# A change to a kernel

A Trainium2 kernel in Tile. Each change is traced through the code before it is run; then its result is given, and at the end why.

## The inputs

From the reference program:

~~~python
D_MODEL = 1024
BATCH = 1
SEQ = 512
DEPTH = 2
GRID_W = 64
CTX_LEN = 256
N_EVEN = (DEPTH + 1) // 2
N_ODD = DEPTH // 2
MLA_HEADS = 8
MLA_Q_RANK = 384
MLA_KV_RANK = 256
MLA_NOPE = 64
MLA_ROPE = 32
MLA_V = 64
MLA_QK = MLA_NOPE + MLA_ROPE
GQA_HEADS = 8
GQA_KV_HEADS = 2
GQA_DIM = 64
EVEN_SPLITS = (MLA_Q_RANK, MLA_KV_RANK, MLA_ROPE, GQA_HEADS * GQA_DIM,
               GQA_KV_HEADS * GQA_DIM, GQA_KV_HEADS * GQA_DIM)
EVEN_IN = sum(EVEN_SPLITS)
EVEN_MIX = MLA_HEADS * MLA_V + GQA_HEADS * GQA_DIM
MLSTM_HEADS = 8
MLSTM_QK = 64
MLSTM_V = 128
MLSTM_CONV = 3
MLSTM_CHUNK = 64
ODD_SPLITS = (2 * MLSTM_HEADS * MLSTM_QK, MLSTM_HEADS * MLSTM_V, MLSTM_HEADS * MLSTM_V, 4 * MLSTM_HEADS)
ODD_IN = sum(ODD_SPLITS)
D_FF = 2816
FFN_CONV = 3
Q_BLOCK = 128
ROPE_THETA = 10000.0
EPS = 1e-6
CHUNK = 64
N_A_LAYERS = DEPTH // 2
N_B_LAYERS = DEPTH - N_A_LAYERS
D_RNN = D_MODEL
N_LRU_BLOCKS = 8
LRU_BLOCK = D_RNN // N_LRU_BLOCKS
CONV_WIDTH = 4
LRU_C = 8.0
N_HEADS = 8
def setup_inputs(seed=0):
    out = dict(first_inputs(seed))
    for name, value in second_inputs(seed + 1).items():
        if name != "x":
            out[name + "_2"] = value
    return out
def setup_inputs(seed=0):
    import zlib
    import numpy as np
    out = dict(_drawn_inputs(seed))
    spreads = {}
    factors = {'norm1_g': 3.262,
     'ffn_conv_b': 7.068,
     'mla_qa_g': 8.0,
     'mla_kva_g': 7.062,
     'mla_q_g': 8.0,
     'mla_k_g': 8.0,
     'gqa_q_g': 8.0,
     'gqa_k_g': 8.0,
     'ml_conv_b': 7.579,
     'ml_out_g': 2.991,
     'ffn1_norm_2': 4.966,
     'ffn2_norm_2': 5.804,
     'mix_norm_2': 3.497,
     'rec_b_a_2': 8.0,
     'rec_b_x_2': 8.0,
     'kv_norm_2': 4.44,
     'k_norm_2': 8.0,
     'q_norm_2': 8.0,
     'lambda_q1_2': 6.787,
     'lambda_q2_2': 12.041,
     'sub_norm_2': 131.707}
    for name, (base, spread) in spreads.items():
        noise = np.random.default_rng([zlib.crc32(name.encode()), seed]).standard_normal(out[name].shape)
        drawn = base * np.exp(spread * noise) if base else spread * noise
        out[name] = __import__('jax').numpy.asarray(drawn.astype(out[name].dtype))
    for name, factor in factors.items():
        out[name] = (out[name] * factor).astype(out[name].dtype)
    return out
~~~

## The kernel

This version passes the check below. Parts that the changes do not touch are left out, as marked.

~~~python
import math
from contextlib import ExitStack
import numpy as np
import concourse.bacc as _bacc
import concourse.bass as bass
import concourse.tile as tile
from concourse import mybir
from concourse.bass_utils import run_bass_kernel_spmd
from concourse.masks import make_identity
F32 = mybir.dt.float32
F32R = mybir.dt.float32r
AF = mybir.ActivationFunctionType
# ... lines 13 to 15 left out
DRAM = bass.MemoryType.DRAM
P = 128
D = 1024
NK = 8
T = 512
TC = 256
TT = T + TC
# ... lines 23 to 28 stand in the diff
    ("norm2_g", 16), ("ffn_conv_b", 44), ("ml_conv_w", 24), ("ml_conv_b", 8), ("ml_out_g", 8),
    ("mla_qa_g", 3), ("mla_kva_g", 2),
    ("ffn_conv_w", 132),
    ("ffn1_norm_2", 16), ("ffn2_norm_2", 16), ("mix_norm_2", 16), ("rec_conv_w_2", 32),
    ("rec_conv_b_2", 8), ("rec_b_a_2", 8), ("rec_b_x_2", 8), ("rec_lambda_2", 8),
    ("kv_norm_2", 8), ("sub_norm_2", 1),
)
def colblock(w, c0, n=P):
    return w[:, c0:c0 + n].rearrange("(k p) n -> p k n", p=P)
class Stream:
# ... lines 39 to 42 left out
    def add(self, key, ap, raw=False):
        self.req.append((key, ap, raw))
# ... lines 45 to 47 left out
        t = self.pool.tile([P, 1024], F32, tag="ws", bufs=self.nst, name=f"ws{j}")
# ... lines 49 to 51 left out
    def _split(self, j):
# ... lines 53 to 59 left out
        self.nc.scalar.activation(h[:, :n], t[:, :n], AF.Copy)
        self.nc.vector.tensor_tensor(l[:, :n], t[:, :n], h[:, :n], ALU.subtract)
# ... lines 62 to 79 left out
    def get(self, key, held=0):
        i = self.i
        assert self.req[i][0] == key, (self.req[i][0], key)
        self.i += 1
        self.advance(i, held)
        return self.hl.pop(i)
class Kernel:
    def __init__(self, tc, I, es):
        self.tc, self.nc, self.I, self.es = tc, tc.nc, I, es
        nc = self.nc
        self.cp = es.enter_context(tc.tile_pool(name="cp", bufs=1))
        self.wp = es.enter_context(tc.tile_pool(name="wp", bufs=1))
# ... lines 92 to 98 left out
        self.ws = Stream(nc, self.wp, 3, 4)
        self.ada_plan, self.ada_run = [], []
    def nm(self, s="t"):
        self.uid += 1
        return f"{s}_{self.uid}"
# ... lines 104 to 107 left out
    def psum(self, **bufs):
        if self.psx is not None:
            self.psx.close()
        self.psx = ExitStack()
        self.ps = self.psx.enter_context(self.tc.tile_pool(name=self.nm("ps"), bufs=1, space=PSUM))
        self.pbufs = bufs or dict(E=1, M=2)
    def bank(self, tag):
        p, n = (self.ps2, 2) if tag == "D" else (self.ps, self.pbufs[tag])
        return p.tile([P, 2, 512] if tag in "DET" else [P, 512], F32, tag=tag, bufs=n, name=self.nm(tag))
    def dbl(self):
        self.nd += 1
        return self.bank("E" if "E" in self.pbufs and self.nd % 3 == 0 else "D")
    def mps(self):
        return self.bank("M")
    def tmp(self, n, dt=F32, tag=None, bufs=2):
        return self.tp.tile([P, n], dt, tag=tag or f"t{n}", bufs=bufs, name=self.nm("t"))
    def consts(self):
        nc, cp = self.nc, self.cp
        self.ident = cp.tile([P, P], F32, name="ident")
        make_identity(nc, self.ident)
        self.ones = cp.tile([P, P], F32, name="ones")
# ... lines 129 to 131 left out
    def vectors(self):
# ... lines 133 to 136 left out
        row = P
        o = 0
        for name, n in VECS:
# ... lines 140 to 146 left out
            while done < n:
                if row == P:
                    i = len(groups)
                    if i < 2:
                        rt = self.tmp(TT, tag="diag", bufs=1) if i else self.tmp(TT, tag="ca", bufs=3)
                    c = max(i - 1, 0) * P
                    groups.append([rt[:, c:c + P], o + done, 0])
                    row = 0
                m = min(n - done, P - row)
                io = groups[-1][0][row:row + m, :], rows[done:done + m, :]
                if len(groups) == 1:
                    self.nc.sync.dma_start(*io)
                else:
                    self.vlate.append(io)
                row += m
                done += m
                groups[-1][2] = row
            o += n
    def vcols(self, first):
        nc = self.nc
        for t, c0, n in self.vgroups[:1] if first else self.vgroups[1:]:
            q = self.mps()
            nc.tensor.transpose(q[:, :n], t[:n, :], self.ident[:n, :n])
# ... lines 170 to 173 left out
    def mm3(self, out, w, k, x, sl, start, stop, nk):
# ... lines 175 to 180 left out
    def split(self, hi, lo, src, eng="v", scale=None):
        nc = self.nc
        if scale is None:
            nc.scalar.activation(hi, src, AF.Copy)
            (nc.vector if eng == "v" else nc.gpsimd).tensor_tensor(lo, src, hi, ALU.subtract)
        else:
            nc.scalar.activation(hi, src, AF.Copy, scale=scale)
            nc.vector.scalar_tensor_tensor(lo, src, scale, hi.bitcast(F32), ALU.mult, ALU.subtract)
    def fm(self, outs, w, x, nk=NK, k0=0, kw=0, first=True, last=True):
        nc = self.nc
        wh, wl = w
        xh, xl = x
        for k in range(nk):
            a = first and k == 0
            z = last and k == nk - 1
            for o, s in outs:
                nc.tensor.matmul(o, wh[:, kw + k], xh[:, k0 + k, s], start=a, stop=False)
            for o, s in outs:
# ... lines 199 to 204 stand in the diff
            nc.scalar.activation(acc, x, AF.Square)
            return
        t = self.tmp(T, tag="sq")
        nt = x.shape[-1]
        nc.scalar.activation(t[:, :nt], x, AF.Square)
        (nc.vector if last else nc.gpsimd).tensor_tensor(acc, acc, t[:, :nt], ALU.add)
    def rcols(self, acc, nt, eps=EPS, dim=D):
        nc = self.nc
        q = self.mps()
        for t in range(nt):
            nc.tensor.matmul(q[:, 2 * t:2 * t + 2], acc[:, t * P:(t + 1) * P], self.ones[:, :2],
                             start=True, stop=True)
        m = self.tmp(8, tag="rc")
        nc.vector.tensor_scalar(m[:, :nt], q[:, :2 * nt].rearrange("p (t u) -> p t u", u=2)[:, :, 0],
                                1.0 / dim, eps, ALU.mult, ALU.add)
        r = self.tmp(8, tag="rr", bufs=4)
        nc.gpsimd.tensor_tensor(r[:, :nt], m[:, :nt], self.mhalf[:, :nt], ALU.pow)
        return r
    def diag(self, r, nt):
        d = self.tmp(TT, tag="diag", bufs=1)
        dv = d[:, :nt * P].rearrange("p (t q) -> p t q", q=P)
        self.nc.vector.tensor_tensor(dv, self.ident.unsqueeze(1).to_broadcast([P, nt, P]),
                                     r[:, :nt].unsqueeze(2).to_broadcast([P, nt, P]), ALU.mult)
        return d
    def rbcast(self, d, nt, out):
        q = self.mps()
        self.nc.tensor.matmul(q[:, :nt * P], self.ones, d[:, :nt * P], start=True, stop=True)
        self.nc.scalar.activation(out, q[:, :nt * P], AF.Copy)
# ... lines 233 to 238 left out
    def deferred(self, gname, g0, eps=EPS):
# ... lines 240 to 242 left out
        d.eps = eps
        d.acc = self.p512.tile([P, T], F32, tag="acc", bufs=1, name=self.nm("acc"))
        d.rB = None
        return d
    def feed(self, d, n, stats=True):
        g = self.v(d.g[0], d.g[1] + n)
        self.split(d.x[0][:, n], d.x[1][:, n], self.xT[:, n], scale=g)
        if stats:
            self.sq_acc(d.acc, self.xT[:, n], n, n == NK - 1)
    def stat1(self, d):
        if getattr(d, "r", None) is not None:
            d.dg = self.diag(d.r, 4)
            return
        d.r = self.rcols(d.acc, 4, d.eps)
        d.dg = self.diag(d.r, 4)
    def stat2(self, d):
        d.rB = self.p512.tile([P, T], F32, tag="rB", bufs=1, name=self.nm("rB"))
        self.rbcast(d.dg, 4, d.rB)
    def plan_swiglu(self, key, wg, wu, wd):
        for gi, (m0, nm) in enumerate(GROUPS):
            for m in range(m0, m0 + nm):
                self.ws.add((key, "g", m), colblock(wg, m * P))
                self.ws.add((key, "u", m), colblock(wu, m * P))
# ... lines 266 to 268 left out
    def plan_down(self, key, gi, wd):
        m0, nm = GROUPS[gi]
        for n in range(NK):
            self.ws.add((key, "d", gi, n), colblock(wd[m0 * P:(m0 + nm) * P], n * P))
    def down512(self, key, gi, hs, scale, on_x=None):
        nc = self.nc
        m0, nm = GROUPS[gi]
        for n in range(NK):
            wh, wl = self.ws.get((key, "d", gi, n))
            q = self.mps()
# ... lines 279 to 283 left out
            x = self.xT[:, n]
# ... lines 285 to 292 left out
    def swiglu(self, key, d, on_x):
        nc = self.nc
        hs = {}
        sl = slice(0, T)
        for gi, (m0, nm) in enumerate(GROUPS):
            for m in range(m0, m0 + nm):
                q = self.dbl()
                w = self.ws.get((key, "g", m))
                self.fm([(q[:, 0], sl)], w, d.x)
                if d.rB is None:
                    self.stat1(d)
                w = self.ws.get((key, "u", m))
                self.fm([(q[:, 1], sl)], w, d.x)
                if d.rB is None:
                    self.stat2(d)
                a, b = self.tmp(T, tag="ta"), self.tmp(T, tag="tb")
                nc.vector.tensor_tensor(a, q[:, 0], d.rB, ALU.mult)
                nc.scalar.activation(a, a, AF.Silu)
                nc.vector.tensor_tensor(b, q[:, 1], d.rB, ALU.mult)
                nc.gpsimd.tensor_tensor(b, a, b, ALU.mult)
                hs[m] = self.htiles()
                self.split(hs[m][0], hs[m][1], b)
# ... lines 315 to 324 stand in the diff
        for j in range(nreq):
            if j in hooks:
                hooks[j]()
            wh, wl = self.ws.get((key, j))
            kc = wh.shape[1]
            for kk in range(kc):
                k = j * kc + kk
                a, z = k == 0, (j == nreq - 1 and kk == kc - 1)
                for t, o in zip(tiles, outs):
                    s = slice(t * P, (t + 1) * P)
                    nc.tensor.matmul(o, xh[:, off + k, s], wh[:, kk], start=a, stop=False)
                    nc.tensor.matmul(o, xh[:, off + k, s], wl[:, kk], start=False, stop=False)
                    nc.tensor.matmul(o, xl[:, off + k, s], wh[:, kk], start=False, stop=z)
            self.ada(ada)
    def plan_nat(self, key, w, c0, n, kc, hooks={}, ada=0):
        nk = w.shape[0] // P
        for j in range(nk // kc):
# ... lines 342 to 344 left out
            self.plan_ada(ada)
    def rec_consts(self):
        nc, cp = self.nc, self.cp
        lam = self.v("rec_lambda_2", 0, 8)
        t = [cp.tile([P, 8], F32, name=f"rcst{i}") for i in range(6)]
        y, w, s, s2, acc, e = t
# ... lines 351 to 358 left out
        nc.vector.memset(acc, 1.0 / 17)
        for k in (15, 13, 11, 9, 7, 5, 3, 1):
            nc.vector.tensor_tensor(acc, acc, s2, ALU.mult)
            nc.vector.tensor_scalar(acc, acc, 1.0 / k, None, ALU.add)
        nc.vector.tensor_tensor(acc, acc, s, ALU.mult)
        nc.vector.tensor_scalar(y, y, 0.0, None, ALU.max)
        nc.vector.scalar_tensor_tensor(acc, acc, 2.0, y, ALU.mult, ALU.add)
        nc.vector.tensor_scalar(w, acc, 4.0, None, ALU.mult)
        nc.vector.tensor_scalar(s, acc, -8.0, None, ALU.mult)
        self.sp4, self.sp8 = w, s
    def plan_rec(self):
        I, ws = self.I, self.ws
        w = I["rec_w_in_2"][0]
        wa, wx = I["rec_w_a_2"][0], I["rec_w_x_2"][0]
        def blk(m):
            ws.add(("ra", m), wa[m].unsqueeze(1))
            ws.add(("rx", m), wx[m].unsqueeze(1))
# ... lines 376 to 409 left out
    def rec(self, d, on_x):
# ... lines 411 to 427 left out
        for m in range(NK):
# ... lines 429 to 440 left out
            cw = [self.v("rec_conv_w_2", 8 * j + m) for j in range(4)]
# ... lines 442 to 448 left out
        A = p5.tile([P, NK, T], F32, tag="al", bufs=2, name="A")
# ... lines 450 to 488 left out
    def rope_loads(self, pool, cname, sname, n, nt, name):
        C = pool.tile([P, nt, n], F32, name=name + "C")
# ... lines 491 to 494 left out
    def rope_gain(self, tabs, gain, blocks):
        nc = self.nc
        C, S = tabs
        nt, n = C.shape[1], C.shape[2]
# ... lines 499 to 508 left out
    def rope(self, out, src, C, S, blocks, tag, out2=None):
# ... lines 510 to 521 left out
    def headms(self, src, h, n, ss, tag="sq", bufs=2):
        nc = self.nc
        t = self.tmp(h * n, tag=tag, bufs=bufs)
        nc.scalar.activation(t, src, AF.Square)
        nc.vector.tensor_reduce(ss, t.rearrange("p (h n) -> p h n", n=n), AX.X, ALU.add)
    def powm(self, out, src, scale, bias, n):
        nc = self.nc
        m = self.tmp(32, tag="pw")
        nc.vector.tensor_scalar(m[:, :n], src, scale, bias, ALU.mult, ALU.add)
        nc.gpsimd.tensor_tensor(out, m[:, :n], self.mhalf[:, :n], ALU.pow)
    def plan_kv(self):
        I = self.I
# ... lines 534 to 537 left out
    def four(self):
        a, b = self.dbl(), self.dbl()
        return [a[:, 0], a[:, 1], b[:, 0], b[:, 1]]
    def kv(self, d):
        nc, I = self.nc, self.I
# ... lines 543 to 546 left out
        C, S = self.rope_tables(kp, "rope2_c", "rope2_s", gk, 64, 4, 1, "kr2")
        for h in range(2):
# ... lines 549 to 552 left out
            for t in range(4):
                v = kp.tile([P, 512], F32, tag="vn", bufs=2, name=self.nm("vn"))
                nc.scalar.activation(v, o[t], AF.Copy, scale=d.r[:, t:t + 1])
                nc.gpsimd.dma_start(self.Vd[t * P:(t + 1) * P, h * 512:(h + 1) * 512], v)
        for h in range(2):
            o = self.four()
            self.nat(("wk", h), 4, d.x, range(4), o)
            for t in range(4):
                kn = kp.tile([P, 512], F32, tag="kn", bufs=2, name=self.nm("kn"))
                nc.scalar.activation(kn, o[t], AF.Copy, scale=d.r[:, t:t + 1])
# ... lines 563 to 565 left out
                self.powm(r, ss, 1.0 / 64, EPS, 8)
                ko = kp.tile([P, 8, 64], F32, tag="ko", bufs=2, name=self.nm("ko"))
                self.rope(ko, kn.rearrange("p (h n) -> p h n", n=64), C[:, t], S[:, t], 1, "ta")
                nc.vector.tensor_tensor(ko, ko, r.unsqueeze(2).to_broadcast([P, 8, 64]), ALU.mult)
                for u in range(2):
                    nc.gpsimd.dma_start(self.Kd[t * P:(t + 1) * P, h * 8:(h + 1) * 8, u, :], ko)
# ... lines 572 to 585 stand in the diff
        b = cp.tile([P, 2], F32, name="lamb")
        nc.vector.memset(b, math.e)
        nc.gpsimd.tensor_tensor(e, b, e, ALU.pow)
# ... lines 589 to 619 stand in the diff
        es, ap = self.pool("ap", "right")
        Q = p5.tile([P, 8, 4, P], F32, tag="al", bufs=2, name="dfQ")
        sc = ap.tile([P, 4, 16], F32, name="qsc")
        m = self.tmp(T, tag="tb")[0:1, :P + 64]
        nc.vector.memset(m, 0.0)
        nc.vector.memset(m[:, 0:64], 1.0)
# ... lines 626 to 629 left out
        def load_v(h):
            V[h] = ap.tile([P, 4, P], F32, tag="dv", bufs=2, name=self.nm("dv"))
# ... lines 632 to 639 left out
        C, S = self.rope_tables(ap, "rope2_c", "rope2_s", gq, 64, 4, 1, "qr2")
# ... lines 641 to 644 left out
        def qsq(h, t):
            st[t]["qsq"] = sq = self.tmp(T, tag="sq")
            nc.scalar.activation(sq.rearrange("p (h n) -> p h n", n=P), Q[:, h * 4:h * 4 + 4, t], AF.Square)
        def qnorm(h, t):
# ... lines 649 to 653 left out
            a, b = (self.tmp(T, tag=n).rearrange("p (h c n) -> p h c n", c=2, n=64) for n in ("tb", "ta"))
            for c in range(2):
                nc.vector.tensor_tensor(a[:, :, c], q[:, :, c], C[:, t].unsqueeze(1).to_broadcast([P, 4, 64]), ALU.mult)
                nc.vector.tensor_tensor(b[:, :, c].rearrange("p h (u e) -> p h u e", u=2),
                                        q[:, :, c].rearrange("p h (u e) -> p h u e", u=2)[:, :, ::-1],
                                        S[:, t].rearrange("p (u e) -> p u e", u=2).unsqueeze(1)
                                        .to_broadcast([P, 4, 2, 32]), ALU.mult)
# ... lines 661 to 667 left out
        U = [dict(W=(i + 1) * P) for h, i in units]
        def S_(u):
            h, i = units[u]
            W = U[u]["W"]
# ... lines 672 to 677 left out
        def X(u):
            h, i = units[u]
            d = U[u]
            W, q = d["W"], d.pop("s")
# ... lines 682 to 690 left out
        def R(u):
            z, W, e = U[u].pop("z"), U[u]["W"], U[u]["e"]
# ... lines 693 to 702 left out
        def Cp(u):
            W = U[u]["W"]
# ... lines 705 to 719 left out
        def piece(h, p, b):
            if p == 0:
                q = st[h]["q"] = ap.tile([P, 2, T], F32R, tag="qs", bufs=2, name=self.nm("qs"))
            for t in range(4):
                src = Q[:, h, t] if p == 0 else kn[h][:, t, p - 1].rearrange("p u e -> p (u e)")
# ... lines 725 to 748 left out
            nc.vector.tensor_reduce(ss[:, :4], st[h].pop("sq"), AX.X, ALU.add)
# ... lines 750 to 768 left out
        for h in range(2):
# ... lines 770 to 776 left out
            for t in range(4):
                q = Q[:, h * 4:h * 4 + 4, t]
                src = o[t].rearrange("p (h n) -> p h n", n=P)
# ... lines 780 to 790 left out
        self.psum(A=1, B=2, V=1)
# ... lines 792 to 800 left out
        self.pipeline(len(units), ((3, Cp), (1, preH), (8, last(n5h)), (0, X), (1, R), (1, preL), (8, last(n5l)),
# ... lines 802 to 804 left out
        self.psum()
        def evac(n, q):
            nc.vector.tensor_tensor(self.xT[:, n], q, self.xT[:, n], ALU.add)
# ... lines 808 to 811 left out
    def ada_consts(self):
        nc, cp = self.nc, self.cp
        self.S2 = cp.tile([P, 8, 2], F32, name="S2")
        for i, n in enumerate(("c", "c_ctx")):
            nc.scalar.activation(self.S2[:, :, i], self.v(n, 0, 8), AF.Silu)
        self.S4 = cp.tile([P, 8, 4], F32R, name="S4")
        self.split(self.S4[:, :, 0:2], self.S4[:, :, 2:4], self.S2)
        self.fold = cp.tile([4, 2], F32, name="fold")
        nc.vector.tensor_tensor(self.fold, self.ident[0:4, 0:2], self.ident[0:4, 2:4], ALU.add)
        self.A = [cp.tile([P, 48, 2], F32, name=f"ada{i}") for i in range(2)]
        self.pending = []
    def ada_jobs(self, *pieces):
        for p in pieces:
            for h in p[2:] or (0, 1):
                for j in range(4):
                    self.ada_plan.append((p[0], p[1], h, j))
                    self.ada_run.append((p[0], p[1], h, j))
    def plan_ada(self, n):
        for i in range(min(n, len(self.ada_plan))):
            layer, piece, h, j = self.ada_plan.pop(0)
            c0 = piece * D + h * 512
            w = self.I["ada_w"][layer]
            self.ws.add(("ada", layer, piece, h, j),
                        w[j * 2 * P:(j + 1) * 2 * P, c0:c0 + 512].rearrange("(k p) n -> p k n", p=P))
    def ada(self, n, flush=True):
        nc = self.nc
        for i in range(n):
# ... lines 839 to 846 stand in the diff
                k = 2 * j + kk
# ... lines 848 to 854 stand in the diff
                    self.ada_flush()
# ... lines 856 to 862 stand in the diff
            b = self.v("ada_b", layer * 48 + i, 4)
            nc.vector.tensor_tensor(self.A[layer][:, i:i + 4], q[:, 0:8].rearrange("p (j u) -> p j u", u=2),
                                    b.unsqueeze(2).to_broadcast([P, 4, 2]), ALU.add)
        self.pending = []
    def mod(self, layer, piece, n, who):
        i = piece * 8 + n
        return self.A[layer][:, i, who:who + 1]
    def scale_cols(self, layer, piece, gname, name):
        t = self.cp.tile([P, 8, 2], F32, name=name)
        g = self.v(gname, layer * 8, 8).unsqueeze(2).to_broadcast([P, 8, 2])
        self.nc.vector.scalar_tensor_tensor(t, self.A[layer][:, piece * 8:piece * 8 + 8], 1.0, g, ALU.add, ALU.mult)
        return t
    def parts(self, ctx):
        r = [(0, slice(0, T), self.xT)]
        if ctx:
            r.append((1, slice(T, TT), self.cT))
        return r
    def mod_sq(self, acc, n, ctx):
        nc = self.nc
        for who, s, x in self.parts(ctx):
            if n == 0:
                nc.scalar.activation(acc[:, s], x[:, n], AF.Square)
            else:
                w = s.stop - s.start
# ... lines 887 to 929 stand in the diff
        nc.scalar.activation(out, src, AF.Identity, bias=b, scale=w[1])
        nc.vector.scalar_tensor_tensor(out[:, 1:n], src[:, 0:n - 1], w[0], out[:, 1:n], ALU.mult, ALU.add)
        nc.vector.scalar_tensor_tensor(out[:, 0:n - 1], src[:, 1:n], w[2], out[:, 0:n - 1], ALU.mult, ALU.add)
    def cffn(self, layer, x, ctx, on_x):
        nc = self.nc
        hs = {}
        lat, cs = slice(0, T), slice(T, TT)
        W = TT if ctx else T
        key = ("cf", layer)
# ... lines 939 to 969 stand in the diff
            q = self.dbl()
            outs = [(q[:, 0], slice(0, T))]
            if ctx:
                outs.append((q[:, 1, :TC], slice(T, TT)))
            for k in range(nm):
                for i, (w, h) in enumerate(((wh, 0), (wh, 1), (wl, 0))):
                    for o, s in outs:
                        nc.tensor.matmul(o, w[:, k], hs[m0 + k][h][:, s], start=k == 0 and i == 0,
                                         stop=k == nm - 1 and i == 2)
            for (who, s, xt), (o, _) in zip(self.parts(ctx), outs):
                nc.vector.scalar_tensor_tensor(xt[:, n], o, self.mod(layer, 5, n, who), xt[:, n], ALU.mult, ALU.add)
            if gi == 3:
                on_x(n)
    def x_tile(self, t):
        I = self.I
        return I["x"][0, t * P:(t + 1) * P, :] if t < 4 else I["ctx"][0, (t - 4) * P:(t - 3) * P, :]
    def plan_start(self):
        self.ada_jobs((0, 1, 0), (0, 0, 0), (0, 1, 1), (0, 0, 1), (0, 2), (0, 4), (0, 3))
        self.plan_ada(8)
    def start(self, x, raw, pool):
# ... lines 990 to 993 left out
        def sq(t):
            h = raw[:, t].rearrange("p (u n) -> p u n", u=2)
            s0, s1 = self.tmp(T, tag="sq"), self.tmp(T, tag="ta")
            nc.scalar.activation(s0, h[:, 0], AF.Square, accum_out=ss[:, t, 0:1])
# ... lines 998 to 1002 left out
        def tr(t):
            nc.vector.tensor_scalar(raw[:, t], raw[:, t], r[:, t:t + 1], None, ALU.mult)
            q[t] = self.dbl().rearrange("p a b -> p (a b)")
            for n in range(NK):
                nc.tensor.transpose(q[t][:, n * P:(n + 1) * P], raw[:, t, n * P:(n + 1) * P], self.ident)
        def cp(t):
            if t % 2:
                nc.vector.tensor_copy(raw[:, t], q.pop(t))
            else:
                nc.scalar.activation(raw[:, t], q.pop(t), AF.Copy)
        self.pipeline(6, ((0, sq), (1, tr), (2, cp)))
        self.a10 = pool.tile([P, 8, 2], F32, name="a10")
        self.start_half(x, raw, 0)
    def start_half(self, x, raw, h):
        nc = self.nc
        self.ada(8, False)
        self.ada_flush()
# ... lines 1020 to 1022 left out
        ts = {}
# ... lines 1024 to 1030 left out
        def parts(i):
            self.split(x[0][:, 4 * h + i], x[1][:, 4 * h + i], ts.pop(i))
        self.pipeline(4, ((0, affine), (1, parts)))
    def plan_attn(self):
        I = self.I
        w = I["att_w_in"][0]
        for g, (c0, n) in enumerate(((672, 384), (1056, 384), (0, 384), (384, 288))):
            self.plan_nat(("ai", g), w, c0, n, 2, hooks={} if g else {2: lambda: self.plan_ada(8)},
                          ada=(0, 2, 2, 0)[g])
# ... lines 1040 to 1052 left out
    def pipeline(n, stages, tail=None):
        for u in range(n + max(l for l, _ in stages)):
            for lag, f in stages:
                if 0 <= u - lag < n:
                    f(u - lag)
            if tail is not None and u >= n:
                tail(u - n)
# ... lines 1060 to 1071 left out
    def attn(self):
        nc, I = self.nc, self.I
# ... lines 1074 to 1086 left out
        M = pM.tile([P, 6, 384], F32, name="rawM")
# ... lines 1088 to 1184 left out
        def prep_g(h, i, b):
# ... lines 1186 to 1194 left out
            t0, t1 = ((0, 4), None, (4, 6))[i]
# ... lines 1196 to 1235 left out
        def run(prep, scores, value, sc, c0):
# ... lines 1237 to 1239 left out
            U = [dict(W=768 if t < 4 else 256) for h, t in units]
# ... lines 1241 to 1320 left out
        Q = pN.tile([P, 6, 8, 96], F32, name="mq")
# ... lines 1322 to 1354 left out
        for t in range(6):
            b = self.dbl()
            s = slice(t * P, (t + 1) * P)
            for k in range(2):
                wh, wl = w[k][0][:, 0], w[k][1][:, 0]
                for i in range(2):
                    cs = slice(i * 512, (i + 1) * 512)
# ... lines 1362 to 1367 left out
            sq = self.tmp(512, tag="sq")
            nc.scalar.activation(sq[:, 0:32], kr, AF.Square, accum_out=sr[:, 0:1])
            sq = self.tmp(512, tag="sq")
# ... lines 1371 to 1398 left out
    def attn_out(self, esO, openx, px):
# ... lines 1400 to 1412 left out
        for n in range(NK):
            wh, wl = self.ws.get(("ao", n))
            q = self.dbl() if n else self.bank("D")
            outs = ((q[:, 0], slice(0, T)), (q[:, 1, :TC], slice(T, TT)))
# ... lines 1417 to 1436 left out
    def plan_mlstm(self, ada=()):
        I, ws = self.I, self.ws
        self.ada_jobs(*((1, p) for p in ada))
        w = I["ml_w_in"][0]
        ws.add(("mg",), colblock(w, 3072, 32))
        for c in (4, 5, 6, 7, 0, 1, 2, 3):
            ws.add(("mqk", c), colblock(w, c * P))
        for h in range(2):
            self.plan_nat(("mv", h), w, 1024 + h * 512, 512, 2, ada=2)
        for c in range(8):
            ws.add(("mo", c), colblock(w, 2048 + c * P))
        self.plan_wout("mw", I["ml_w_out"][0])
    def ml_gates(self, x, pg):
        nc, I = self.nc, self.I
# ... lines 1451 to 1461 left out
        bias = pg.tile([P, 2], F32, name="mgb")
# ... lines 1463 to 1473 left out
        nc.scalar.activation(e, e, AF.Ln, bias=1.0)
# ... lines 1475 to 1512 left out
    def ml_in(self, x, es7, on_x):
        nc, I = self.nc, self.I
# ... lines 1515 to 1519 left out
        self.od = self.dp.tile([8, P, T], F32, name="mod")
        lat, cs = slice(0, T), slice(T, TT)
        R4 = self.ml_gates(x, pg)
        for c in (4, 5, 6, 7, 0, 1, 2, 3):
            isk = c >= 4
            q = self.dbl()
            outs = [(q[:, 0], lat)] + ([(q[:, 1, :TC], cs)] if isk else [])
            self.fm(outs, self.ws.get(("mqk", c)), x)
            a = pg.tile([P, TT], F32, tag="mca", bufs=2, name=self.nm("mca"))
            cw = [self.v("ml_conv_w", j * 8 + c) for j in range(3)]
            cb = self.v("ml_conv_b", c)
            self.conv3(a[:, lat], q[:, 0], cw, cb, T)
            W = T
            if isk:
                self.conv3(a[:, cs], q[:, 1, :TC], cw, cb, TC)
                W = TT
# ... lines 1536 to 1556 left out
    def ml_heads(self, x, esi, pi, es7, on_x):
# ... lines 1558 to 1561 left out
        U = [dict(c=TC + P * j, Wf=TC + P * (j + 1), Wb=P * (4 - j) + TC) for h, j in units]
        def til(shape, tag, bufs, dt=F32, pool=None):
# ... lines 1564 to 1622 left out
        def M(u):
# ... lines 1624 to 1643 left out
        def Tr(u):
# ... lines 1645 to 1647 left out
            for t in range(6):
                src = f[:, t * P:(t + 1) * P] if t <= j + 2 else b[:, (t - j - 2) * P:(t - j - 1) * P]
# ... lines 1650 to 1678 left out
        def n5(h):
            st[h]["t"] = t = self.tmp(T, tag="tb")
            nc.vector.scalar_tensor_tensor(t, st[h].pop("f"), self.v("ml_out_g", h), st[h].pop("so"), ALU.mult, ALU.mult)
        def n6h(h):
            nc.scalar.activation(hl[0][:, h], st[h]["t"], AF.Copy)
        def n6l(h):
            nc.vector.tensor_tensor(hl[1][:, h], st[h].pop("t"), hl[0][:, h], ALU.subtract)
        def at(k, f, dh=0):
# ... lines 1687 to 1691 left out
        for c in range(8):
            q = self.dbl()[:, 0]
            w = self.ws.get(("mo", c))
# ... lines 1695 to 1699 left out
            self.fm([(q, slice(0, T))], w, x)
            v = self.tmp(T, tag="tb")
# ... lines 1702 to 1705 left out
        self.psum(T=1, V=1, B=1)
# ... lines 1707 to 1711 left out
        self.pipeline(len(units), ((3, CpA), (4, Ev), (-2, decay), (0, at(0, keysH, 1)), (0, at(1, queriesH, 1)),
                                   (10, last(n6h)), (5, last(n2)), (0, M), (0, at(1, keysL, 1)),
# ... lines 1714 to 1717 left out
        self.psum()
        def evac(n, q):
            nc.vector.scalar_tensor_tensor(self.xT[:, n], q, self.mod(1, 2, n, 0), self.xT[:, n], ALU.mult, ALU.add)
# ... lines 1721 to 1723 left out
        es.close()
        esp.close()
    def main(self, out):
        nc, tc, es, I = self.nc, self.tc, self.es, self.I
        f1, f2 = "ffn1_w_%s_2", "ffn2_w_%s_2"
        def plan_sw(key, f, layer):
# ... lines 1730 to 1743 stand in the diff
        plan_sw("b", f2, 0)
        self.plan_kv()
        plan_sw("c", f1, 1)
        self.plan_diff()
        plan_sw("d", f2, 1)
        self.vectors()
        esO = self.attn()
        def openx():
            self.px = es.enter_context(tc.tile_pool(name="px", bufs=1))
            self.xT = self.px.tile([P, NK, T], F32, name="xT")
            self.esc, pc = self.pool("pc", "left")
            self.cT = pc.tile([P, NK, TC], F32, name="cT")
            self.acc = pc.tile([P, TT], F32, name="accm")
        self.attn_out(esO, openx, lambda n: self.mod_sq(self.acc, n, True))
        es7, p7 = self.pool("p7b", "right")
# ... lines 1759 to 1768 stand in the diff
        self.p512 = es.enter_context(tc.tile_pool(name="p512", bufs=1))
        def ffn(f):
            eh, self.hp = self.pool(self.nm("hp"), "right")
            f()
            eh.close()
        x5 = self.acts512()
# ... lines 1775 to 1785 left out
        d5.acc = d4.acc
# ... lines 1787 to 1791 left out
        d5.r, d5.dg = d4.r, None
# ... lines 1793 to 1797 left out
        for t in range(4):
            for h in range(2):
                q = self.mps()
                for n in range(4):
                    nc.tensor.transpose(q[:, n * P:(n + 1) * P], self.xT[:, h * 4 + n, t * P:(t + 1) * P], self.ident)
                o = self.tmp(T, tag="ta" if h else "tb")
                if h:
                    nc.vector.tensor_copy(o, q)
                else:
# ... lines 1807 to 1835 stand in the diff
    a = ang.astype(np.float64)
    return np.cos(a).astype(np.float32), (np.sin(a) * sg).astype(np.float32)
def axial(n_tokens, rot):
    rows = n_tokens // 64
    row = np.repeat(np.arange(rows), 64).astype(np.float32)
    col = np.tile(np.arange(64), rows).astype(np.float32)
    nf = rot // 4
    inv = inv_freq(np.arange(nf), nf)
    ar, ac = row[:, None] * inv, col[:, None] * inv
    return cos_sin(np.concatenate([ar, ar, ac, ac], axis=-1), np.concatenate([-np.ones(nf), np.ones(nf)] * 2))
def const_inputs():
    ang = np.arange(T, dtype=np.float32)[:, None] * inv_freq(np.arange(0, 64, 2), 64)[None, :]
    c2, s2 = cos_sin(np.concatenate([ang, ang], axis=-1), np.concatenate([-np.ones(32), np.ones(32)]))
# ... lines 1849 to 1851 left out
_DATA = ['x', 'c', 'ctx', 'c_ctx', 'ada_w', 'ada_b', 'norm1_g', 'norm2_g', 'ffn_w_up', 'ffn_conv_w', 'ffn_conv_b',
# ... lines 1853 to 1877 left out
~~~

## The check

Each version is built for the chip and then run in the instruction-level simulator with its race detector on. The run must end, and the outputs must be finite and agree with the reference within bounds. A version can fail by a data race, a semaphore race, a deadlock, NaN or inf, wrong values, a read of memory that it has not written, or a refusal by the build. The simulator fills memory that was never written with NaN and refuses most reads of bytes that still belong to an earlier tile. Tile gives a tile its slot at its first write; tiles of one tag take their slots in the order in which the code first writes them, while other ready work may be reordered; a deadlock over slots is found when the kernel is built.

## Change 1, to the kernel above

~~~diff
--- before.py
+++ after.py
@@ -23,6 +23,7 @@
 DFF = 2816
 NFF = 22
 EPS = 1e-6
+NF = DFF // P
 GROUPS = ((0, 6), (6, 6), (12, 5), (17, 5))
 VECS = (
     ("c", 8), ("c_ctx", 8), ("ada_b", 96), ("norm1_g", 16),
@@ -199,6 +200,10 @@
                 nc.tensor.matmul(o, wh[:, kw + k], xl[:, k0 + k, s], start=False, stop=False)
             for o, s in outs:
                 nc.tensor.matmul(o, wl[:, kw + k], xh[:, k0 + k, s], start=False, stop=z)
+    def fm_side(self, jobs, x, nk=NK):
+        for k in range(nk):
+            for outs, w in jobs:
+                self.fm(outs, w, x, 1, k, k, k == 0, k == nk - 1)
     def sq_acc(self, acc, x, n, last):
         nc = self.nc
         if n == 0:
@@ -315,10 +320,6 @@
                 if m == m0 and gi:
                     self.down512(key, gi - 1, hs, 0.5)
         self.down512(key, 3, hs, 0.5, on_x)
-    def load_x(self, src):
-        nc = self.nc
-        for n in range(NK):
-            nc.gpsimd.dma_start(self.xT[:, n], src[n * P:(n + 1) * P, :])
     def nat(self, key, nreq, x, tiles, outs, off=0, hooks={}, ada=0):
         nc = self.nc
         xh, xl = x
@@ -572,14 +573,14 @@
         es.close()
     def lam_consts(self):
         nc, cp, I = self.nc, self.cp, self.I
-        v = cp.tile([P, 4, 64], F32, name="lamv")
+        v = self.tmp(T, tag="ta")[:, :256].rearrange("p (i n) -> p i n", n=64)
         for i, n in enumerate(("lambda_q1_2", "lambda_k1_2", "lambda_q2_2", "lambda_k2_2")):
             ap = I[n]
             if len(ap.shape) == 2:
                 ap = ap.rearrange("a b -> (a b)")
             nc.gpsimd.dma_start(v[:, i, :], ap.partition_broadcast(P))
         e = cp.tile([P, 2], F32, name="lame")
-        t = cp.tile([P, 2, 64], F32, name="lamt")
+        t = self.tmp(T, tag="tb")[:, :128].rearrange("p (i n) -> p i n", n=64)
         v4 = v.rearrange("p (a b) n -> p a b n", b=2)
         nc.vector.tensor_tensor(t, v4[:, :, 0], v4[:, :, 1], ALU.mult)
         nc.vector.tensor_reduce(e, t, AX.X, ALU.add)
@@ -589,31 +590,11 @@
         self.nlam = cp.tile([P, 1], F32, name="nlam")
         self.li = 0.8 - 0.6 * math.exp(-0.3)
         nc.vector.scalar_tensor_tensor(self.nlam, e[:, 1:2], -self.li, e[:, 0:1], ALU.add, ALU.subtract)
-    def sel_consts(self):
-        nc, cp = self.nc, self.cp
-        t = cp.tile([P, 8, 8], F32, name="self32")
-        nc.vector.memset(t, 0.0)
-        for h in range(8):
-            nc.vector.memset(t[:, h, h:h + 1], 1.0)
-        self.sel = cp.tile([P, 8, 8], F32R, name="sel")
-        nc.vector.tensor_copy(self.sel, t)
-        self.selT = cp.tile([8, 8, P], F32R, name="selT")
-        nc.vector.tensor_copy(self.selT, self.ident[0:8, 0:8].unsqueeze(2).to_broadcast([8, 8, P]))
     def plan_diff(self):
         I = self.I
         for h in range(2):
             self.plan_nat(("wq", h), I["attn_w_q_2"][0], h * 512, 512, 2)
         self.plan_wout("wo", I["attn_w_o_2"][0])
-    def hn_sq(self, d, o):
-        d["sq"] = t = self.tmp(T, tag="sq")
-        self.nc.scalar.activation(t, o, AF.Square)
-    def hn_cols(self, d, eps):
-        d["r"] = self.rcols(d.pop("sq"), 4, eps, P)
-    def hn_diag(self, d):
-        d["dg"] = self.diag(d.pop("r"), 4)
-    def hn_bcast(self, d):
-        d["rB"] = q = self.mps()
-        self.nc.tensor.matmul(q, self.ones, d.pop("dg")[:, :T], start=True, stop=True)
     def diff(self, d, on_x):
         nc, I = self.nc, self.I
         p5 = self.p512
@@ -839,8 +820,10 @@
             if not self.ada_run or self.ws.req[self.ws.i][0] != ("ada",) + self.ada_run[0]:
                 return
             layer, piece, h, j = self.ada_run.pop(0)
+            if j == 1:
+                self.ada_flush()
             if j == 0:
-                self.ada_q = self.mps()
+                self.ada_q = self.bank("A" if "A" in self.pbufs else "M")
             q = self.ada_q
             w = self.ws.get(("ada", layer, piece, h, j))
             for kk in range(2):
@@ -848,7 +831,7 @@
                 nc.tensor.matmul(q[0:4], self.S4[:, k], w[0][:, kk], start=k == 0, stop=False)
                 nc.tensor.matmul(q[0:4], self.S4[:, k], w[1][:, kk], start=False, stop=k == 7)
             if j == 3:
-                row = self.tmp(512, tag="sq")
+                row = self.tmp(512, tag="arow", bufs=1)
                 nc.scalar.activation(row[0:4], q[0:4], AF.Copy)
                 self.pending.append((layer, piece, h, row))
                 if flush:
@@ -856,7 +839,7 @@
     def ada_flush(self):
         nc = self.nc
         for layer, piece, h, row in self.pending:
-            q = self.mps()
+            q = self.bank("A" if "A" in self.pbufs else "M")
             for j in range(4):
                 nc.tensor.matmul(q[:, 2 * j:2 * j + 2], row[0:4, j * P:(j + 1) * P], self.fold, start=True, stop=True)
             i = piece * 8 + h * 4
@@ -887,43 +870,18 @@
                 t = self.tmp(T, tag="sq")
                 nc.scalar.activation(t[:, :w], x[:, n], AF.Square)
                 (nc.vector if n == NK - 1 else nc.gpsimd).tensor_tensor(acc[:, s], acc[:, s], t[:, :w], ALU.add)
-    def mod_rB(self, pool, acc, ctx):
-        nt = 6 if ctx else 4
-        r = self.rcols(acc, nt)
-        d = self.tmp(TT, tag="diag", bufs=1)
-        dv = d[:, :nt * P].rearrange("p (t q) -> p t q", q=P)
-        self.nc.vector.tensor_tensor(dv, self.ident.unsqueeze(1).to_broadcast([P, nt, P]),
-                                     r[:, :nt].unsqueeze(2).to_broadcast([P, nt, P]), ALU.mult)
-        q = self.dbl()
-        rB = pool.tile([P, TT], F32, tag="rBm", bufs=1, name=self.nm("rBm"))
-        self.nc.tensor.matmul(q[:, 0], self.ones, d[:, :T], start=True, stop=True)
-        self.nc.scalar.activation(rB[:, :T], q[:, 0], AF.Copy)
-        if ctx:
-            self.nc.tensor.matmul(q[:, 1, :TC], self.ones, d[:, T:TT], start=True, stop=True)
-            self.nc.scalar.activation(rB[:, T:], q[:, 1, :TC], AF.Copy)
-        return rB
-    def mod_chunk(self, x, n, rB, a, layer, piece, ctx):
-        nc = self.nc
-        for who, s, src in self.parts(ctx):
-            w = s.stop - s.start
-            t = self.tmp(T, tag="ta")
-            sh = self.mod(layer, piece, n, who)
-            nc.vector.scalar_tensor_tensor(t[:, :w], src[:, n], a[:, n, who:who + 1], rB[:, s], ALU.mult, ALU.mult)
-            hi, lo = x[0][:, n, s], x[1][:, n, s]
-            nc.scalar.activation(hi, t[:, :w], AF.Identity, bias=sh)
-            nc.vector.scalar_tensor_tensor(lo, t[:, :w], sh, hi.bitcast(F32), ALU.add, ALU.subtract)
     def plan_cffn(self, layer, ada=()):
         self.ada_jobs(*ada)
         I = self.I
         wu, wd = I["ffn_w_up"][layer], I["ffn_w_down"][layer]
         for gi, (m0, nm) in enumerate(GROUPS):
             for m in range(m0, m0 + nm):
-                self.ws.add(("cg", layer, m), colblock(wu, m * P))
-                self.ws.add(("cu", layer, m), colblock(wu, DFF + m * P))
+                for i, kk in enumerate(("cg", "cu")):
+                    self.ws.add((kk, layer, m), colblock(wu, i * DFF + m * P))
+                    if 0 < m < NF - 1:
+                        self.plan_ada(1)
                 if m == m0 and gi:
                     self.plan_down(("cf", layer), gi - 1, wd)
-                if m % 4 == 2:
-                    self.plan_ada(4)
         self.plan_down(("cf", layer), 3, wd)
     def conv3(self, out, src, w, b, n):
         nc = self.nc
@@ -939,31 +897,39 @@
         for gi, (m0, nm) in enumerate(GROUPS):
             for m in range(m0, m0 + nm):
                 q = self.dbl()
-                c = self.mps() if ctx else None
+                if ctx:
+                    c = [self.mps() for i in range(1 if m else 2)]
+                    c = [c[i % len(c)][:, i * TC:(i + 1) * TC] for i in range(2)]
+                jobs = []
                 for i, kk in enumerate(("cg", "cu")):
                     outs = [(q[:, i], lat)]
                     if ctx:
-                        outs.append((c[:, i * TC:(i + 1) * TC], cs))
-                    self.fm(outs, self.ws.get((kk, layer, m)), x)
+                        outs.append((c[i], cs))
+                    jobs.append((outs, self.ws.get((kk, layer, m), i if m == 0 else 0)))
+                    if m:
+                        self.fm(*jobs[-1], x)
+                        if m < NF - 1:
+                            self.ada(1, False)
+                if m == 0:
+                    self.fm_side(jobs, x)
                 a = self.tmp(TT, tag="ca", bufs=3)
                 cw = [self.v("ffn_conv_w", layer * 66 + j * 22 + m) for j in range(3)]
                 cb = self.v("ffn_conv_b", layer * 22 + m)
                 self.conv3(a[:, lat], q[:, 0], cw, cb, T)
                 if ctx:
-                    self.conv3(a[:, cs], c[:, :TC], cw, cb, TC)
+                    self.conv3(a[:, cs], c[0], cw, cb, TC)
                 nc.scalar.activation(a[:, :W], a[:, :W], AF.Silu)
                 nc.vector.tensor_tensor(a[:, lat], a[:, lat], q[:, 1], ALU.mult)
                 if ctx:
-                    nc.vector.tensor_tensor(a[:, cs], a[:, cs], c[:, TC:], ALU.mult)
+                    nc.vector.tensor_tensor(a[:, cs], a[:, cs], c[1], ALU.mult)
                 hs[m] = self.htiles(W)
                 self.split(hs[m][0], hs[m][1], a[:, :W], eng="p")
                 if m == m0 and gi:
                     self.cdown(layer, gi - 1, hs, ctx, on_x)
-                if m % 4 == 2:
-                    self.ada(4)
         self.cdown(layer, 3, hs, ctx, on_x)
     def cdown(self, layer, gi, hs, ctx, on_x):
         nc = self.nc
+        self.ada_flush()
         m0, nm = GROUPS[gi]
         for n in range(NK):
             wh, wl = self.ws.get((("cf", layer), "d", gi, n))
@@ -1730,14 +1696,8 @@
             self.plan_swiglu(key, I[f % "gate"][layer], I[f % "up"][layer], I[f % "down"][layer])
         self.plan_start()
         self.plan_attn()
-        self.ada_jobs((0, 5))
-        self.plan_ada(8)
-        self.plan_cffn(0, ada=((1, 1), (1, 0)))
-        self.ada_jobs((1, 2))
-        self.plan_ada(8)
-        self.plan_mlstm(ada=(4, 3))
-        self.ada_jobs((1, 5))
-        self.plan_ada(8)
+        self.plan_cffn(0, ada=((0, 5), (1, 1), (1, 0), (1, 2), (1, 4)))
+        self.plan_mlstm(ada=(3, 5))
         self.plan_cffn(1)
         plan_sw("a", f1, 0)
         self.plan_rec()
@@ -1759,10 +1719,11 @@
         x7 = (p7.tile([P, NK, TT], F32R, name="x7h"), p7.tile([P, NK, TT], F32R, name="x7l"))
         esh, self.hp = self.pool("hp0", "right")
         self.mod_norm(x7, 0, 4, 3, "norm2_g", True)
+        self.psum(M=2, A=2)
         self.cffn(0, x7, True, lambda n: self.mod_sq(self.acc, n, True))
+        self.psum()
         esh.close()
         self.mod_norm(x7, 1, 1, 0, "norm1_g", True)
-        self.sel_consts()
         self.esc.close()
         self.acc = self.px.tile([P, T], F32, name="accm")
         self.ml_in(x7, es7, lambda n: self.mod_sq(self.acc, n, False))
@@ -1807,29 +1768,43 @@
                     nc.scalar.activation(o, q, AF.Copy)
                 nc.sync.dma_start(out[0, t * P:(t + 1) * P, h * T:(h + 1) * T], o)
     def mod_norm(self, x, layer, psc, psh, gname, ctx):
-        self.ada(4, False)
+        nc = self.nc
         nt = 6 if ctx else 4
+        parts = self.parts(ctx)
+        W = nt * P
+        r = self.rcols(self.acc, nt)
         a = self.scale_cols(layer, psc, gname, f"a{layer}{psc}")
-        r = self.rcols(self.acc, nt)
         d = self.tmp(TT, tag="diag", bufs=1)
-        dv = d[:, :nt * P].rearrange("p (t q) -> p t q", q=P)
-        self.nc.vector.tensor_tensor(dv, self.ident.unsqueeze(1).to_broadcast([P, nt, P]),
-                                     r[:, :nt].unsqueeze(2).to_broadcast([P, nt, P]), ALU.mult)
-        self.ada(4, False)
-        rB = self.mod_rB2(d, ctx)
-        for n in range(NK):
-            self.mod_chunk(x, n, rB, a, layer, psh, ctx)
-        self.ada_flush()
-    def mod_rB2(self, d, ctx):
-        nc = self.nc
         q = self.dbl()
-        rB = self.tmp(TT, tag="ca", bufs=3)
-        nc.tensor.matmul(q[:, 0], self.ones, d[:, :T], start=True, stop=True)
-        nc.scalar.activation(rB[:, :T], q[:, 0], AF.Copy)
-        if ctx:
-            nc.tensor.matmul(q[:, 1, :TC], self.ones, d[:, T:TT], start=True, stop=True)
-            nc.scalar.activation(rB[:, T:], q[:, 1, :TC], AF.Copy)
-        return rB
+        rB = q.rearrange("p a b -> p (a b)")
+        for t0, t1 in ((0, 4), (4, nt))[:len(parts)]:
+            s, n = slice(t0 * P, t1 * P), t1 - t0
+            nc.vector.tensor_tensor(d[:, s].rearrange("p (t q) -> p t q", q=P),
+                                    self.ident.unsqueeze(1).to_broadcast([P, n, P]),
+                                    r[:, t0:t1].unsqueeze(2).to_broadcast([P, n, P]), ALU.mult)
+            nc.tensor.matmul(rB[:, s], self.ones, d[:, s], start=True, stop=True)
+        on_pool = (1, 3, 5)
+        ts = {}
+        def scaled(n):
+            ts[n] = t = self.tmp(TT, tag="ca", bufs=3)
+            for who, s, src in parts:
+                nc.vector.scalar_tensor_tensor(t[:, s], src[:, n], a[:, n, who:who + 1], rB[:, s], ALU.mult, ALU.mult)
+        def high(n):
+            t, hi = ts[n], x[0][:, n, :W]
+            for who, s, _ in parts:
+                nc.scalar.activation(t[:, s] if n in on_pool else hi[:, s], t[:, s], AF.Identity,
+                                     bias=self.mod(layer, psh, n, who))
+            if n in on_pool:
+                nc.scalar.activation(hi, t[:, :W], AF.Copy)
+        def low(n):
+            t, hi, lo = ts.pop(n), x[0][:, n, :W], x[1][:, n, :W]
+            if n in on_pool:
+                nc.gpsimd.tensor_tensor(lo, t[:, :W], hi, ALU.subtract)
+                return
+            for who, s, _ in parts:
+                nc.vector.scalar_tensor_tensor(lo[:, s], t[:, s], self.mod(layer, psh, n, who), hi[:, s].bitcast(F32),
+                                               ALU.add, ALU.subtract)
+        self.pipeline(NK, ((0, scaled), (0, high), (1, low)))
 def inv_freq(k, n):
     return (10000.0 ** (-k.astype(np.float64) / n)).astype(np.float32)
 def cos_sin(ang, sg):
~~~

### Trace

1. The hunks in order:
 - `NF = DFF // P` = 22.
 - `fm_side` interleaves two jobs over k.
 - `load_x`, `sel_consts`, the `hn_*` methods, `mod_rB`, `mod_chunk` and `mod_rB2` are removed.
 - `lam_consts` moves `v` and `t` from pool `cp` to tags `ta` and `tb`.
 - `ada` flushes at `j == 1`, takes bank `A` when that tag exists, and puts its row in tag `arow`, bufs 1. `ada_flush` picks its bank the same way.
 - `plan_cffn` and `cffn` place one ada job after each of `cg` and `cu` for m = 1..20; m = 0 uses `fm_side` with two `M` banks; `cdown` flushes first.
 - `main` redistributes the ada pieces and opens `psum(M=2, A=2)` around the first `cffn`.
 - `mod_norm` reads `rB` from PSUM and splits its low part between VectorE and GpSimd.

2. Does the plan order equal the run order? The plan for m in 1..20 is `cg`, ada, `cu`, ada, then the down requests where `m == m0 and gi`. The run does `get(cg)`, `fm`, `ada(1, False)`, `get(cu)`, `fm`, `ada(1, False)`, and later `cdown`. For m = 0 and m = 21 neither side has ada. The orders agree.

3. Job counts. `plan_cffn(0)` receives five pieces of 8 jobs, 40 in all, and has 20 × 2 = 40 places. `plan_mlstm` gets two pieces, 16 jobs, and its two `plan_nat` calls have 4 requests × 2 jobs each, 16. Then `plan_cffn(1)` calls `plan_ada(1)` on an empty list, and in the run `if not self.ada_run` returns. The start pieces make 40 jobs; 8 + 8 + 16 are visible, and lines 1040 to 1052 are left out. The old `mod_norm` used pieces 4 and 3 of layer 0 before its final flush, which means that those jobs had finished by then, so no surplus should shift the new list.

4. Is each modulation piece written before its reader? Piece (0,5) takes jobs 0 to 7, m = 1..4. Its first half is flushed at the next `j == 1`, job 5 (m = 3), its second at job 9 (m = 5). The first `cdown` comes at m = 6. At m = 6 jobs 10 and 11 are j = 2 and 3 of (1,1) half 0, leaving one pending row, which `cdown` flushes. At m = 17 jobs 32 and 33 are j = 0 and 1, so nothing is pending. Job 39 ends (1,4) at m = 20, and the last `cdown` flushes it. Hence (1,1), (1,0), (1,2) and (1,4) exist before `mod_norm(x7, 1, 1, 0, ...)` and the later mLSTM readers. Pieces (1,3) and (1,5) come from the `mv` requests, before the final norm and `cffn(1)`. No missing write remains here.

5. Can `arow` with one slot lock? In `start_half`, `ada(8, False)` writes row 1 at job 3, opens a new `ada_q` at job 4, flushes row 1 at job 5, and writes row 2 at job 7. Row 1's four matmuls are emitted before row 2's first write. The trailing `ada_flush()` consumes row 2. Only rows 0:4 are written and only `row[0:4]` is read. With tag `M`, job 5 holds `ada_q` plus the flush bank, two tiles; the first `ada_q` was freed by the row copy. Two slots suffice.

6. PSUM total under `psum(M=2, A=2)`: `D` has 2 × 2 banks, `M` 2, `A` 2, total 8 banks. That fills the 8 banks the Trainium skill's PSUM page gives, without excess. `"A" in "DET"` is false, so `A` is one [128, 512] bank. `dbl` sees no `E` and chooses `D`. The pool that is replaced may hold `rB` in `E`, but all its readers are emitted before `psum` closes it, and the release carries their dependencies.

7. Does `fm_side` destroy a partial sum? Trip k = 0 starts both groups, trips 1..6 add, k = 7 stops; `first` and `last` are `k == 0` and `k == 7`, and `kw = k0 = k`. The PSUM page says that a starting matmul clears written-bits for the whole bank in the quadrants it writes, so two open groups that both start in one bank and quadrant would lose data. Here q[:, 0] and q[:, 1] are 2 KiB apart, two banks. With m = 0 the list has two `M` tiles: `c[0]` is M1[:, 0:256], `c[1]` is M2[:, 256:512], again two banks. For m = 1 there is one tile, but the `cg` group has stopped before the `cu` group begins; the clear touches bits, not data. The ada group between them lives in `A`. The sums survive.

8. Weight lifetime at m = 0: `get(cg)` has held 0, `get(cu)` has held 1, and both are read in `fm_side`. The body of `advance` is left out; its `held` argument is there to retain an earlier weight, and the printed lines show no slot excess.

9. `mod_norm` broadcast. The diagonal is written for [0:512] and matmul fills bank 0 of `rB`; with context, [512:768] fills bank 1 at [0:256]. Every column that `scaled` reads is written. Its VectorE instruction has one PSUM tensor input; `a` is a pointer scalar in SBUF, so the two-PSUM-input restriction does not apply. `src` widths are 512 and 256, matching `s`.

10. Low parts. For n = 1, 3, 5, ACT adds the bias into `t`, copies `t` to `hi`, and GpSimd computes `t - hi`: all SBUF, legal for GpSimd, and equal to the biased value minus its rounded part. For n = 0, `t` stays unbiased, `hi` gets the bias, and VectorE computes `(t + sh) - hi`. At n = 7 the same VectorE branch runs. No branch adds the bias twice. The pipeline holds at most two `ca` tiles: `scaled(u)`, `high(u)`, `low(u-1)`; three slots exist.

11. `lam_consts`: four DMAs write 4 × 64 = 256 columns of `v`, exactly those viewed; `t` is 128 columns, written by the multiply before the reduce. Both are [128, 512] tiles under `ta` and `tb`, and both are consumed inside the method, with `nlam` still in `cp`. Is space strained? `arow` adds 2 KiB, while `cp` loses about 6 KiB, `selT` alone being 4 KiB. Growth is negative.

12. Removed names: no printed line still calls `sel`, `selT`, `hn_*`, `load_x` or `mod_chunk`; a use in left-out lines cannot be shown. In `cffn(1)` `c` is unset, yet every use sits under `if ctx`.

13. Weighing: the riskiest new access is the pair of interleaved context groups at m = 0, and `c[i % len(c)]` over two tiles closes it. The next is the one-slot `arow`, closed by the flush at `j == 1`. What remains is hidden use of a removed attribute or the hidden prefetch. The forecast is that this version passes.

Verdict before the run: it passes the check (chance of passing: 86 in 100).

### Result

The version passed the check.

## Why change 1 passed

A near version deadlocked:

~~~text
DeadlockException: Deadlock detected!
Tile ws198_10835 (needed by I-10836, InstDMACopy from kernel.py::50) is waiting for a slot of tag 'ws' of pool 'wp' (bufs=3); all of that tag's slots are held by ws195_10594, ws196_10639, ws197_10684.
If the tiles on a line above must be live at the same time, raise bufs= for their tag or give some of them another tag.
  line 1872, in kernel: with tile.TileContext(nc) as tc:
~~~

From that version to this one (the hunks that bear on the fault; 7 others are left out):

~~~diff
--- before.py
+++ after.py
@@ -24,4 +24,5 @@
 NFF = 22
 EPS = 1e-6
+NF = DFF // P
 GROUPS = ((0, 6), (6, 6), (12, 5), (17, 5))
 VECS = (
@@ -902,5 +879,5 @@
                 for i, kk in enumerate(("cg", "cu")):
                     self.ws.add((kk, layer, m), colblock(wu, i * DFF + m * P))
-                    if m:
+                    if 0 < m < NF - 1:
                         self.plan_ada(1)
                 if m == m0 and gi:
@@ -932,5 +909,6 @@
                     if m:
                         self.fm(*jobs[-1], x)
-                        self.ada(1, False)
+                        if m < NF - 1:
+                            self.ada(1, False)
                 if m == 0:
                     self.fm_side(jobs, x)
@@ -1719,6 +1697,6 @@
         self.plan_start()
         self.plan_attn()
-        self.plan_cffn(0, ada=((0, 5), (1, 1), (1, 0), (1, 2), (1, 4), (1, 3)))
-        self.plan_mlstm(ada=(5,))
+        self.plan_cffn(0, ada=((0, 5), (1, 1), (1, 0), (1, 2), (1, 4)))
+        self.plan_mlstm(ada=(3, 5))
         self.plan_cffn(1)
         plan_sw("a", f1, 0)
~~~

The easiest place to break is the swap of PSUM pools around the first `cffn`. `self.psum(M=2, A=2)` puts the ada accumulator in `A`, and the following `self.psum()` closes that pool. An accumulator opened at `j == 0` must therefore finish its four jobs inside `cffn`.

Here five pieces give 40 jobs and m = 1..20 gives 40 places. Job 39 is `j == 3`, at m = 20, and the last `cdown` flushes its row before the swap.

The near version listed six pieces, 48 jobs, and ran two at every m from 1 to 21: 42. Jobs 40 and 41, `j` 0 and 1 of piece (1, 3), left `ada_q` open in a closed pool, its remaining matmuls planned with the `mv` requests. The next `mod_norm` needs `mps()` from the new pool. Pool and `D` tiles total 8 banks, so that space waits for `ada_q`, while the `mv` work waits for the `x7` which `mod_norm` writes.

The message names only the weight queue: `ws198` waits behind `ws195` to `ws197`. Likely these are mLSTM weights fetched ahead; left-out plan lines prevent an exact count. The slot rule comes from the message, the job counts from the code. The shorter piece list and `if 0 < m < NF - 1` each end the jobs on a whole group; neither is shown run alone.

On a chip. No chip run of this version is shown, and a pass in the simulator leaves that open.

The trace in hindsight. Steps 3 and 4 decided it: 40 jobs in 40 places, with the last job at m = 20 and its row flushed by the last `cdown`. That is the count which keeps the accumulator inside its pool, but the trace used it only for request order and for modulation pieces being written in time. Step 6 asked what outlives the replaced pool for `rB` alone, and did not ask it for `ada_q` at the closing `self.psum()`. Step 13 named other accesses as the riskiest.

Steps 3, 8 and 12 leaned on left-out lines: the remaining start jobs, `advance`, and hidden uses of removed names. The pass settles those doubts for this build and simulator run.

To carry over. When a multi-job accumulation gets its own bank tag in a temporarily opened PSUM pool, count the jobs run before that pool closes and check that the last one ends a whole group with its result flushed.
